# Start-up ordering on the scalar engine between the forget-gate logit matmuls and the first rounded weight halves in `whi`

A Trainium2 kernel in raw Bass, reviewed for correctness before it was run.

## The reference

~~~python
import math
import jax, jax.numpy as jnp
from jax import lax
import numpy as np
D_MODEL = 2048
BATCH = 1
SEQ = 256
DEPTH = 1
N_META = 16
BLOCK_Q = 128
ROPE_THETA = 500000.0
EPS = 1e-6
N_DIFF_HEADS = 8
DIFF_HEAD_DIM = 64
DIFF_V_DIM = 2 * DIFF_HEAD_DIM
DIFF_ROT_DIM = DIFF_HEAD_DIM // 4
N_FOX_HEADS = 8
FOX_HEAD_DIM = 128
N_BRANCH = 2
DIFF_QK_W = N_DIFF_HEADS * 2 * DIFF_HEAD_DIM
DIFF_V_W = N_DIFF_HEADS * DIFF_V_DIM
FOX_W = N_FOX_HEADS * FOX_HEAD_DIM
W_IN_SPLITS = (DIFF_QK_W, DIFF_QK_W, DIFF_V_W, FOX_W, FOX_W, FOX_W, N_FOX_HEADS, D_MODEL, D_MODEL)
W_IN_COLS = sum(W_IN_SPLITS)
PEER_HEADS = 8
PEER_N_KEYS = 128
PEER_N_EXPERTS = PEER_N_KEYS * PEER_N_KEYS
PEER_KEY_DIM = 128
PEER_HALF = PEER_KEY_DIM // 2
PEER_TOPK = 16
PEER_CHUNK = 128
kernel_name = 'hybrid_diff_fox_peer_meta'
def rms_norm(x, g):
    x32 = x.astype(jnp.float32)
    y = x32 * lax.rsqrt(jnp.mean(x32 * x32, axis=-1, keepdims=True) + EPS)
    return (y * g.astype(jnp.float32)).astype(x.dtype)
def rope_tables(length, rot_dim):
    inv = ROPE_THETA ** (-jnp.arange(0, rot_dim, 2, dtype=jnp.float32) / rot_dim)
    ang = jnp.arange(length, dtype=jnp.float32)[:, None] * inv[None, :]
    return jnp.cos(ang), jnp.sin(ang)
def partial_rope(x, cos, sin):
    half = cos.shape[-1]
    r = 2 * half
    shape = (1, cos.shape[0]) + (1,) * (x.ndim - 3) + (half,)
    c, s = cos.reshape(shape), sin.reshape(shape)
    xr = x[..., :r].astype(jnp.float32)
    x1, x2 = xr[..., :half], xr[..., half:]
    rot = jnp.concatenate([x1 * c - x2 * s, x2 * c + x1 * s], axis=-1).astype(x.dtype)
    return jnp.concatenate([rot, x[..., r:]], axis=-1)
def block_ranges(length):
    n_blocks = (length - N_META) // BLOCK_Q
    return [(0, N_META)] + [(N_META + i * BLOCK_Q, N_META + (i + 1) * BLOCK_Q) for i in range(n_blocks)]
def causal_mask(lo, hi):
    qpos = jnp.arange(lo, hi)
    kpos = jnp.arange(hi)
    return kpos[None, :] <= qpos[:, None]
def diff_attention(q1, q2, k1, k2, v, lam):
    scale = DIFF_HEAD_DIM ** -0.5
    outs = []
    for lo, hi in block_ranges(q1.shape[1]):
        mask = causal_mask(lo, hi)
        def probs(q, k):
            s = jnp.einsum('bqhd,bkhd->bhqk', q[:, lo:hi], k[:, :hi]).astype(jnp.float32) * scale
            return jax.nn.softmax(jnp.where(mask, s, -jnp.inf), axis=-1)
        p = probs(q1, k1) - lam * probs(q2, k2)
        outs.append(jnp.einsum('bhqk,bkhd->bqhd', p.astype(v.dtype), v[:, :hi]))
    return jnp.concatenate(outs, axis=1)
def forgetting_attention(q, k, v, cum_logf):
    scale = FOX_HEAD_DIM ** -0.5
    outs = []
    for lo, hi in block_ranges(q.shape[1]):
        mask = causal_mask(lo, hi)
        s = jnp.einsum('bqhd,bkhd->bhqk', q[:, lo:hi], k[:, :hi]).astype(jnp.float32) * scale
        s = s + cum_logf[:, :, lo:hi, None] - cum_logf[:, :, None, :hi]
        p = jax.nn.softmax(jnp.where(mask, s, -jnp.inf), axis=-1)
        outs.append(jnp.einsum('bhqk,bkhd->bqhd', p.astype(v.dtype), v[:, :hi]))
    return jnp.concatenate(outs, axis=1)
def split_cols(y, sizes):
    points, acc = [], 0
    for sz in sizes[:-1]:
        acc += sz
        points.append(acc)
    return jnp.split(y, points, axis=-1)
def peer(h, w_query, sub_keys, expert_u, expert_v):
    b, length, d = h.shape
    t = h.reshape(b * length, d)
    n_tok = t.shape[0]
    q = (t @ w_query).reshape(n_tok, PEER_HEADS, 2, PEER_HALF)
    s = jnp.einsum('thcd,hcnd->thcn', q, sub_keys).astype(jnp.float32)
    v1, i1 = lax.top_k(s[:, :, 0], PEER_TOPK)
    v2, i2 = lax.top_k(s[:, :, 1], PEER_TOPK)
    cand = (v1[..., :, None] + v2[..., None, :]).reshape(n_tok, PEER_HEADS, PEER_TOPK * PEER_TOPK)
    best, j = lax.top_k(cand, PEER_TOPK)
    e_idx = (jnp.take_along_axis(i1, j // PEER_TOPK, axis=-1) * PEER_N_KEYS
             + jnp.take_along_axis(i2, j % PEER_TOPK, axis=-1))
    gate = jax.nn.softmax(best, axis=-1)
    pad = (-n_tok) % PEER_CHUNK
    tp = jnp.pad(t, ((0, pad), (0, 0))).reshape(-1, PEER_CHUNK, d)
    ep = jnp.pad(e_idx, ((0, pad), (0, 0), (0, 0))).reshape(-1, PEER_CHUNK, PEER_HEADS, PEER_TOPK)
    gp = jnp.pad(gate, ((0, pad), (0, 0), (0, 0))).reshape(-1, PEER_CHUNK, PEER_HEADS, PEER_TOPK)
    def chunk(args):
        tc, ec, gc = args
        u_sel = expert_u[ec]
        a = jax.nn.gelu(jnp.einsum('cd,chkd->chk', tc, u_sel).astype(jnp.float32), approximate=False)
        w = (gc * a).astype(tc.dtype)
        return jnp.einsum('chk,chkd->cd', w, expert_v[ec])
    out = lax.map(chunk, (tp, ep, gp))
    return out.reshape(-1, d)[:n_tok].reshape(b, length, d)
def setup_inputs(seed: int = 0) -> dict:
    key = jax.random.key(seed)
    ks = jax.random.split(key, 24)
    f32 = jnp.float32
    nrm = lambda k, shape, sc: jax.random.normal(k, shape, f32) * sc
    L_ = DEPTH
    return {
        'x': nrm(ks[0], (BATCH, SEQ, D_MODEL), 1.0),
        'meta_tokens': nrm(ks[1], (N_META, D_MODEL), 1.0),
        'norm_mix_g': 1.0 + nrm(ks[2], (L_, D_MODEL), 0.02),
        'w_in': nrm(ks[3], (L_, D_MODEL, W_IN_COLS), D_MODEL ** -0.5),
        'b_forget': 2.0 + nrm(ks[4], (L_, N_FOX_HEADS), 0.5),
        'b_gate': nrm(ks[5], (L_, N_BRANCH, D_MODEL), 0.02),
        'diff_q_norm_g': 1.0 + nrm(ks[6], (L_, DIFF_HEAD_DIM), 0.02),
        'diff_k_norm_g': 1.0 + nrm(ks[7], (L_, DIFF_HEAD_DIM), 0.02),
        'fox_q_norm_g': 1.0 + nrm(ks[8], (L_, FOX_HEAD_DIM), 0.02),
        'fox_k_norm_g': 1.0 + nrm(ks[9], (L_, FOX_HEAD_DIM), 0.02),
        'lambda_q1': nrm(ks[10], (L_, DIFF_HEAD_DIM), 0.1),
        'lambda_k1': nrm(ks[11], (L_, DIFF_HEAD_DIM), 0.1),
        'lambda_q2': nrm(ks[12], (L_, DIFF_HEAD_DIM), 0.1),
        'lambda_k2': nrm(ks[13], (L_, DIFF_HEAD_DIM), 0.1),
        'diff_subln_g': 1.0 + nrm(ks[14], (L_, DIFF_V_DIM), 0.02),
        'w_branch_diff': nrm(ks[15], (L_, DIFF_V_W, D_MODEL), DIFF_V_W ** -0.5),
        'w_branch_fox': nrm(ks[16], (L_, FOX_W, D_MODEL), FOX_W ** -0.5),
        'w_out': nrm(ks[17], (L_, D_MODEL, D_MODEL), D_MODEL ** -0.5),
        'norm_peer_g': 1.0 + nrm(ks[18], (L_, D_MODEL), 0.02),
        'peer_w_query': nrm(ks[19], (L_, D_MODEL, PEER_HEADS * PEER_KEY_DIM), D_MODEL ** -0.5),
        'peer_sub_keys': nrm(ks[20], (L_, PEER_HEADS, 2, PEER_N_KEYS, PEER_HALF), PEER_HALF ** -0.5),
        'peer_expert_u': nrm(ks[21], (L_, PEER_N_EXPERTS, D_MODEL), D_MODEL ** -0.5),
        'peer_expert_v': nrm(ks[22], (L_, PEER_N_EXPERTS, D_MODEL), PEER_HEADS ** -0.5),
    }
def reference(x, meta_tokens, norm_mix_g, w_in, b_forget, b_gate, diff_q_norm_g, diff_k_norm_g,
              fox_q_norm_g, fox_k_norm_g, lambda_q1, lambda_k1, lambda_q2, lambda_k2, diff_subln_g,
              w_branch_diff, w_branch_fox, w_out, norm_peer_g, peer_w_query, peer_sub_keys,
              peer_expert_u, peer_expert_v):
    b = x.shape[0]
    meta = jnp.broadcast_to(meta_tokens.astype(x.dtype)[None], (b, N_META, D_MODEL))
    h_res = jnp.concatenate([meta, x], axis=1)
    length = h_res.shape[1]
    cos, sin = rope_tables(length, DIFF_ROT_DIM)
    for l in range(DEPTH):
        h = rms_norm(h_res, norm_mix_g[l])
        dq, dk, dv, fq, fk, fv, f_logit, g_a, g_b = split_cols(h @ w_in[l], W_IN_SPLITS)
        dq = partial_rope(rms_norm(dq.reshape(b, length, N_DIFF_HEADS, 2, DIFF_HEAD_DIM), diff_q_norm_g[l]), cos, sin)
        dk = partial_rope(rms_norm(dk.reshape(b, length, N_DIFF_HEADS, 2, DIFF_HEAD_DIM), diff_k_norm_g[l]), cos, sin)
        dv = dv.reshape(b, length, N_DIFF_HEADS, DIFF_V_DIM)
        lam_init = 0.8 - 0.6 * math.exp(-0.3 * l)
        lam = (jnp.exp(jnp.sum(lambda_q1[l].astype(jnp.float32) * lambda_k1[l].astype(jnp.float32)))
               - jnp.exp(jnp.sum(lambda_q2[l].astype(jnp.float32) * lambda_k2[l].astype(jnp.float32)))
               + lam_init)
        o_diff = diff_attention(dq[..., 0, :], dq[..., 1, :], dk[..., 0, :], dk[..., 1, :], dv, lam)
        o_diff = rms_norm(o_diff, diff_subln_g[l]) * (1.0 - lam_init)
        y_diff = o_diff.reshape(b, length, DIFF_V_W) @ w_branch_diff[l]
        fq = rms_norm(fq.reshape(b, length, N_FOX_HEADS, FOX_HEAD_DIM), fox_q_norm_g[l])
        fk = rms_norm(fk.reshape(b, length, N_FOX_HEADS, FOX_HEAD_DIM), fox_k_norm_g[l])
        fv = fv.reshape(b, length, N_FOX_HEADS, FOX_HEAD_DIM)
        log_f = jax.nn.log_sigmoid((f_logit + b_forget[l]).astype(jnp.float32))
        cum_logf = jnp.transpose(jnp.cumsum(log_f, axis=1), (0, 2, 1))
        o_fox = forgetting_attention(fq, fk, fv, cum_logf)
        y_fox = o_fox.reshape(b, length, FOX_W) @ w_branch_fox[l]
        merged = jax.nn.sigmoid(g_a + b_gate[l, 0]) * y_diff + jax.nn.sigmoid(g_b + b_gate[l, 1]) * y_fox
        h_res = h_res + merged @ w_out[l]
        h2 = rms_norm(h_res, norm_peer_g[l])
        h_res = h_res + peer(h2, peer_w_query[l], peer_sub_keys[l], peer_expert_u[l], peer_expert_v[l])
    return h_res[:, N_META:]
_drawn_inputs = setup_inputs
def setup_inputs(seed=0):
    import zlib
    import numpy as np
    out = dict(_drawn_inputs(seed))
    spreads = {}
    factors = {'b_gate': 5.61,
     'diff_q_norm_g': 3.004,
     'diff_k_norm_g': 3.153,
     'fox_q_norm_g': 17.527,
     'fox_k_norm_g': 18.597,
     'lambda_q1': 6.328,
     'diff_subln_g': 9.302,
     'norm_peer_g': 11.389}
    for name, (base, spread) in spreads.items():
        noise = np.random.default_rng([zlib.crc32(name.encode()), seed]).standard_normal(out[name].shape)
        drawn = base * np.exp(spread * noise) if base else spread * noise
        out[name] = __import__('jax').numpy.asarray(drawn.astype(out[name].dtype))
    for name, factor in factors.items():
        out[name] = (out[name] * factor).astype(out[name].dtype)
    return out
~~~

## The kernel before

This version failed with a data race:

~~~text
RaceCondition: Single-core race (core 0)
WRITE(whi) without proper synchronization with prior op READ(whi) which is DVE instruction #3, but this WRITE is only synchronized with DVE instructions through #0.
Prior Instruction I-6252 : DVE TensorTensor wait:S[forget_weights_hi]>=1 out=[dt.float32r@whi_set+3200:[[4096, 128], [1, 128]]] in=[dt.float32@arena_set+12560:[[32768, 128], [1, 128]], dt.float32@whi_set+3072:[[4096, 128], [1, 128]]] op=AluOpType.subtract  update:S[forget_weights_lo]++1
Current Instruction I-2747 : ACT Activation wait:S[half_landed3]>=16 out=[dt.float32r@whi_set+3072:[[4096, 128], [1, 1024]]] in=[dt.float32@raw_set+3072:[[4096, 128], [1, 1024]], 0, 1, 0] func=ActivationFunctionType.Copy  update:S[hi_done]++1
~~~

Parts that the change does not touch are left out, as marked.

~~~python
import numpy as np
from contextlib import ExitStack
import concourse.bass as bass
from concourse import mybir
F32 = mybir.dt.float32
F32R = mybir.dt.float32r
U32 = mybir.dt.uint32
BF16 = mybir.dt.bfloat16
ACT = mybir.ActivationFunctionType
ALU = mybir.AluOpType
AX = mybir.AxisListType
ds = bass.ds
P = 128
D = 2048
KC = D // P
META = 16
T = 256
L = META + T
HEADS = 8
PER_HEAD = 10
NK = 128
TOPK = 16
NSEL = HEADS * TOPK
TD = 192
TS = T - TD
NS = TOPK // 2
ROWS = HEADS * NS
RING = 3
EPS = 1e-6
LAM_INIT = 0.2
HALF = 1024
NEG = -1e30
LOWEST = -3.0e38
B_W_IN = HEADS * PER_HEAD
B_BRANCH, B_OUT, B_QUERY, B_U, B_V = KC, KC, HEADS, NK, NK
F_BRANCH = B_W_IN
F_OUT = F_BRANCH + B_BRANCH
F_QUERY = F_OUT + B_OUT
F_U = F_QUERY + B_QUERY
F_V = F_U + B_U
BLOCKS = F_V + B_V
PIECES = [(0, 2), (2, 4), (4, 8), (8, 12), (12, 16)]
STARTS = {a: n for n, (a, b) in enumerate(PIECES)}
QK_AT = {"dq": (0, T), "dk": (T, L), "fq": (T + L, T), "fk": (2 * T + L, L)}
QK_W = 2 * (T + L)
PAIRS = (0, 2, 6, 7, 8, 9)
WIDES = (1, 3, 4, 5)
KEYS = (META + P, META + 2 * P)
SC_W = sum(KEYS)
CONSTS = [("mean2048", P), ("eps", 1), ("rope_cos", T + L), ("rope_sin", T + L), ("mask", SC_W), ("mean64", P),
          ("mean128", P), ("ident", P), ("one", 1), ("rows01", 3),
          ("iota16", TOPK), ("token", 2), ("coef", 4)]
FIRST_CONSTS = P + 1
FIRST_PARAMS = KC + KC * HEADS
PARAMS = [("g_mix", KC), ("w_forget", KC * HEADS), ("g_peer", KC), ("b_gate", 2 * KC), ("g_dq", 1), ("g_dk", 1), ("g_fq", 1), ("g_fk", 1),
# ... lines 56 to 116 left out
def hybrid_layer(nc, stream, u_cols, u_rows, v_rows, x_t, params, consts, h1_rows, gates_at, out):
    with ExitStack() as ctx:
        def sb(name, cols, dt=F32):
            return ctx.enter_context(nc.sbuf_tensor(name, [P, cols], dt))
        def sem(name):
            return ctx.enter_context(nc.semaphore(name))
# ... lines 123 to 128 left out
        psum = ctx.enter_context(nc.psum_tensor("psum", [P, 8 * 512], F32))
# ... lines 130 to 145 left out
        MID = NK * T // 2
# ... lines 147 to 158 left out
        C = {n: c_sb[:, a:a + w] for n, (a, w) in c_at.items()}
# ... lines 160 to 238 left out
        W = arena[:, 0:NK * TD].rearrange("p (c t) -> p c t", c=NK)
# ... lines 240 to 247 left out
        W_AT = (2 * KC * T, 0)
# ... lines 249 to 253 left out
        TURN = 15
        ROUTES = 2 * HEADS
        BEFORE = 12
# ... lines 257 to 274 left out
        ROUTE_STEPS = {m: [(t, k) for t in range(ROUTES) for k in range(8) if route_at(t, k) == m]
                       for m in range(-BEFORE, 2 * B_U)}
        GATE_STEPS = {route_at(t, 7) + 3: t for t in range(ROUTES)}
        ROW_STEPS = {row_at(n): n for n in range(2 * ROWS)}
        assert len(ROW_STEPS) == 2 * ROWS
        h1_low, h1_high, res, low_rows = arena[:, D:2 * D], arena[:, 2 * D:3 * D], got[0], got[1]
        U_BANKS = (0, 1, 2, 3)
# ... lines 282 to 296 left out
        normed, split_hi, split_lo = sem("normed"), sem("x_hi_done"), sem("x_lo_done")
        forget_ps, forget_e = sem("forget_logits"), sem("forget_ln")
        forget_abs, cum_done, cum_moved, lam_dots, lam_exp = (
            sem("forget_abs"), sem("cum_done"), sem("cum_moved"), sem("lambda_dots"), sem("lambda_exp"))
# ... lines 301 to 423 left out
        def _(pe):
# ... lines 425 to 470 left out
            for k in range(KC):
                if k in STARTS:
                    pe.wait_ge(split_lo, STARTS[k] + 1)
                for n, (w, x) in enumerate(((wf_hi, xhi), (wf_hi, xlo), (wf_lo, xhi))):
                    last = mm(psum[0:HEADS, 6 * 512:6 * 512 + L], w[:, k * HEADS:(k + 1) * HEADS], x[:, k, :],
                              start=k == 0 and n == 0, stop=k == KC - 1 and n == 2)
            last.then_inc(forget_ps, 1)
            pe.wait_ge(first_loaded, 16)
            for n in range(4):
# ... lines 480 to 498 left out
                    if p == 2:
                        pe.wait_ge(bank_free, i * PER_HEAD + 4)
                        pe.wait_ge(o_ready, i * 2 + 1)
                        mm(bank(2, 0, T), C["mean64"], sq("dq"), start=True, stop=True)
                        mm(bank(3, 0, L), C["mean64"], sq("dk"), start=True, stop=True).then_inc(head_ms, 1)
                    if p == 4:
                        pe.wait_ge(bank_free, i * PER_HEAD + 6)
                        mm(bank(2, T, T), C["mean128"], sq("fq"), start=True, stop=True)
                        mm(bank(4, 0, L), C["mean128"], sq("fk"), start=True, stop=True).then_inc(head_ms, 1)
                    if p == 5:
                        pe.wait_ge(roped, i + 1)
                        for c, b in enumerate((3, 6)):
                            r = slice(64 * c, 64 * c + 64)
                            for n, keys in enumerate(KEYS):
                                last = mm(bank(b, n * KEYS[0], keys), piece("dq", n * P, P)[r], piece("dk", 0, keys)[r],
                                          start=True, stop=True)
                        last.then_inc(scored, 1)
                    if p == 6:
                        pe.wait_ge(head_normed, i * 2 + 2)
                        pe.wait_ge(cum_fixed, i + 1)
                        for n, keys in enumerate(KEYS):
                            acc = bank(4, n * KEYS[0], keys)
                            mm(acc, piece("fq", n * P, P), piece("fk", 0, keys), start=True, stop=False)
                            last = mm(acc, cum_q[:, n * P:(n + 1) * P], cum_k[:, 0:keys], start=False, stop=True)
                        last.then_inc(scored, 1)
                    if p in (5, 6):
                        j, b = p - 5, (7, 5)[p - 5]
                        pe.wait_ge(bank_free, i * PER_HEAD + p + 2)
                        nc.tensor.transpose(psum[0:META, b * 512:b * 512 + P], vT[j][:, 0:META], C["ident"])
                        for n in range(2):
                            last = nc.tensor.transpose(bank(b, P + n * P, P), vT[j][:, META + n * P:META + (n + 1) * P],
                                                       C["ident"])
                        last.then_inc(vt_done, 1)
                    if p in (7, 8):
                        j, b = p - 7, (3, 4)[p - 7]
                        pe.wait_ge(prob_ready, i * 2 + j + 1)
                        src = prob[0 if j == 0 else 2]
                        for n in range(2):
                            a = n * KEYS[0]
                            nc.tensor.transpose(psum[0:META, b * 512 + n * P:b * 512 + (n + 1) * P],
                                                src[:, a:a + META], C["ident"])
                            nc.tensor.transpose(bank(b, T + n * P, P), src[:, a + META:a + META + P], C["ident"])
                        if j == 0:
                            pe.wait_ge(v_ready, i * 2 + 1)
                        last = nc.tensor.transpose(bank(7, 384, P) if j == 0 else bank(6, 0, P),
                                                   src[:, KEYS[0] + META + P:SC_W], C["ident"])
                        last.then_inc(pt_done, 1)
                    if p in (8, 9):
                        j = p - 8
                        pe.wait_ge(pt_ready, i * 2 + j + 1)
                        pe.wait_ge(o_ready, i * 2 + j + 1)
                        pe.wait_ge(v_ready, i * 2 + j + 1)
                        if j:
                            mm(bank(7, 0, T), C["mean128"], o_sq, start=True, stop=True).then_inc(o_ms, 1)
                        mm(bank(2, j * T, T), v[j][:, 0:P], pT[j][:, 0:T], start=True, stop=False)
                        mm(bank(2, j * T, T), v[j][:, P:2 * P], pT[j][:, T:2 * T], start=False, stop=False)
                        mm(bank(2, j * T + P, P), v[j][:, 2 * P:3 * P], pT[j][:, 2 * T:2 * T + P],
                           start=False, stop=True).then_inc(pv_done, 1)
            hi, both = [yhi[:, k, :] for k in range(KC)], [y_both[:, k] for k in range(KC)]
            def branch_block(i, q, split):
                pe.wait_ge(bank_free, i * 2 + (F_BRANCH + q + 1))
                base = i * 4 + 2 * F_BRANCH
                pair_half(base, 2 * q, 2 + q % 2, both[0:8], hi[0:8], True, True, split[0])
                pair_half(base, 2 * q + 1, q % 2, both[8:16], hi[8:16], True, True, split[1])
            branch_block(0, 0, ({0: 6, 2: 7, 4: 8}, {0: 9, 4: 10}))
            branch_block(0, 1, ({}, {}))
            with pe.Fori(0, B_BRANCH // 2 - 1) as i:
                for q in range(2, 4):
                    branch_block(i, q, ({}, {}))
            def h1_square(k, n, start, stop):
                pe.wait_ge(sq_done, n)
                return mm(bank(7, 0, T), C["mean2048"], h2_sq[:, ds(k, 1), :].rearrange("p a t -> p (a t)"),
                          start=start, stop=stop, skip_group_check=True)
            for q in range(2):
                pair_block(2 * F_OUT, 2 * q, F_OUT + q + 1, q, both, hi, None if q else 10)
            h1_square(0, 5, True, False)
            with pe.Fori(0, B_OUT // 2 - 1) as i:
                for q in range(2, 4):
                    pair_block(i * 4 + 2 * F_OUT, 2 * q, i * 2 + (F_OUT + q + 1), q - 2, both, hi)
                    h1_square(i * 2 + (q - 1), i * 2 + (q + 4), False, False)
            h1_square(KC - 1, KC + 4, False, True).then_inc(ms_done, 1)
            def h1_to_rows(b, at, first, end):
                for k in range(first, end):
                    last = nc.tensor.transpose(bank(at, (k - first) * P, P), h1T[:, k, b * P:(b + 1) * P], C["ident"])
                last.then_inc(rows_ps, 1)
            pe.wait_ge(bank_free, 2 + F_QUERY)
            h1_to_rows(1, 0, KC // 2, KC)
            h1_to_rows(0, 2, 0, KC)
            pe.wait_ge(std_done, 2)
            h1_to_rows(1, 6, 0, KC // 2)
            pe.wait_ge(rows_act, 1)
            hi, both = [zhi[:, k] for k in range(KC)], [z_all[:, :, k] for k in range(KC)]
            def head_scores(h):
                pe.wait_ge(bank_free, 2 + F_QUERY + h + 1)
                if h:
                    pe.wait_ge(scores_sb, h)
                for b in range(2):
                    for c in range(2):
                        r = slice(64 * c, 64 * c + 64)
                        last = mm(score_bank(h, c)[:, b * NK:(b + 1) * NK], qT[r, h, b * P:(b + 1) * P],
                                  C["sub_keys"][r, h * NK:(h + 1) * NK], start=True, stop=True)
                last.then_inc(key_scores, 1)
            for q in range(B_QUERY):
                pair_block(2 * F_QUERY, 2 * q, F_QUERY + q + 1, q % 2, both, hi, None if q else 15)
                if q == 1:
                    pe.wait_ge(rows_act, 2)
                    pe.wait_ge(x_doubled, 1)
                if q:
                    head_scores(q - 1)
                if q == 1:
                    for k in range(KC):
                        last = nc.tensor.transpose(bank(4, k * P, P), x_twice[:, k].rearrange("p r t -> p (r t)"), C["ident"])
                    last.then_inc(x_rows_ps, 1)
            def low(q, c):
                return lows[q % 2][:, c // 8, c % 8 * P:(c % 8 + 1) * P]
            def expert_block(base, b, q):
                hi_w, at = whi[:, q % 2 * D:(q % 2 + 1) * D], U_BANKS[q]
                if b in (2, 3):
                    pe.wait_ge(scores_sb, HEADS)
                else:
                    pe.wait_ge(bank_free, base + b + 1 - (2 if b > 3 else 0))
                pe.wait_ge(hi_done, base * 2 + 2 * b + 2)
                for c in range(KC):
                    mm(bank(at, 0, 2 * TD), hi_w[:, c * P:(c + 1) * P], z_all[:, :, c, 0:TD // TS, :], start=c == 0, stop=False)
                pe.wait_ge(lo_done, base * 2 + 2 * b + 2)
                for c in range(KC):
                    last = mm(bank(at, 0, TD), low(q, c), zhi[:, c, 0:TD // TS, :], start=False, stop=c == KC - 1)
                last.then_inc(half_done, 2)
            for b in range(4):
                expert_block(F_U, b, b)
                if b == 0:
                    head_scores(HEADS - 1)
            with pe.Fori(0, B_U // 4 - 1) as i:
                for q in range(4):
                    expert_block(i * 4 + F_U, 4 + q, q)
            def value_block(base, c, first, last_one=False):
                q = c % 2
                hi_w = whi[:, q * D:(q + 1) * D]
                def part(b, j, at, weights, low_part, begin, end):
                    for n in range(2):
                        src = lows[q][:, j, n * 512:(n + 1) * 512] if low_part else hi_w[:, (2 * j + n) * 512:(2 * j + n + 1) * 512]
                        last = mm(at[:, (b * 4 + j * 2 + n) * 512:(b * 4 + j * 2 + n + 1) * 512], weights, src,
                                  start=begin, stop=end, skip_group_check=True)
                    return last
                pe.wait_ge(w_hi, base + c + 1)
                pe.wait_ge(hi_done, base * 2 + 2 * F_V + 2 * c + 2)
                if first:
                    pe.wait_ge(bank_free, F_V)
                part(0, 0, psum, Whi[q][:, 0:P], False, first, False)
                if first:
                    pe.wait_ge(bank_free, 2 + F_V)
                part(0, 1, psum, Whi[q][:, 0:P], False, first, False)
                pe.wait_ge(w_lo, base + c + 1)
                if first:
                    pe.wait_ge(row_used, ROWS)
                for j in range(2):
                    part(0, j, psum, Wlo[q][:, 0:P], False, False, False)
                    part(1, j, psum, Wboth[q], False, first, False)
                pe.wait_ge(lo_done, base * 2 + 2 * F_V + 2 * c + 2)
                for j in range(2):
                    last = part(1, j, psum[0:TS, :], Whi[q][:, P:TD], True, False, True)
                    if last_one:
                        last.then_inc(low_products, 1)
                for j in range(2):
                    part(0, j, psum, Whi[q][:, 0:P], True, False, True).then_inc(half_done, 1)
            value_block(0, 0, True)
            value_block(0, 1, False)
            with pe.Fori(0, B_V // 2 - 2) as i:
                for q in range(2):
                    value_block(i * 2, 2 + q, False)
            value_block(0, B_V - 2, False)
            value_block(0, B_V - 1, False, True)
        @block.scalar
        def _(act):
            A = nc.scalar.activation
            ch = Chain(act, act_s)
            eps = C["eps"]
            def x_hi(c):
                act.wait_ge(x_loaded[c], 16)
                for k in range(4 * c, 4 * c + 4):
                    last = A(xhi[:, k, :], xT[:, k, :], ACT.Copy, scale=C["g_mix"][:, k:k + 1])
                    if k + 1 in [b for _, b in PIECES]:
                        last.then_inc(split_hi, 1)
            def x_square(c):
                A(hn[:, 4 * c:4 * c + 4, :], xT[:, 4 * c:4 * c + 4, :], ACT.Square).then_inc(sq_done, 1)
            act.wait_ge(few_loaded, 16)
            x_hi(0)
            A(wf_hi, C["w_forget"], ACT.Copy).then_inc(wf_split, 1)
            x_square(0)
            x_hi(1)
            x_square(1)
            x_hi(2)
            x_square(2)
            hi_half(act, 0, 0)
            x_hi(3)
            x_square(3)
            hi_half(act, 0, 1)
            act.wait_ge(first_loaded, 16)
            A(scal[:, 8:9], C["eps"], ACT.Sqrt)
            hi_half(act, 0, 2)
            hi_half(act, 0, 3)
            act.wait_ge(ms_done, 1)
            A(rstd0, bank(7, 0, L), ACT.Sqrt, bias=eps).then_inc(std_done, 1)
            act.nop().then_inc(bank_free, 2)
            act.nop().then_inc(o_ready, 1)
            def forget_act():
                act.wait_ge(lam_dots, 1)
                A(scal[:, 4:6], scal[:, 2:4], ACT.Exp).then_inc(lam_exp, 1)
                act.wait_ge(forget_abs, 1)
                ch.link(A(fg[2][0:HEADS, :], fg[1][0:HEADS, :], ACT.Exp))
                A(fg[3][0:HEADS, :], fg[2][0:HEADS, :], ACT.Ln, bias=C["one"][0:HEADS, 0:1]).then_inc(forget_e, 1)
            act.wait_ge(padding_set, 1)
            def head(i, first=False):
                names = ["dq", "dk", "fq", "fk"]
                for p in range(PER_HEAD):
                    if p == 9:
                        act.wait_ge(half_done, i * 20 + 2 * p + 1)
                        hi_half(act, i * 20, 2 * p + 4)
                        A(sm[:, 18:19], C["eps"], ACT.Sqrt)
                    act.wait_ge(half_done, i * 20 + 2 * p + 2)
                    if p in (0, 2):
                        at, n = QK_AT[names[p]]
                        A(qk_raw[:, at:at + n], bank(p % 2, T, T), ACT.Copy).then_inc(low_copied, 1)
                    elif p > 5:
                        g = i * 4 + (p - 6)
                        A(gates[:, ds(g, 1), :].rearrange("p a t -> p (a t)"), bank(p % 2, T, T),
                          ACT.Copy).then_inc(low_copied, 1)
                    if p == 9:
                        act.wait_ge(o_ms, i + 1)
                        A(o_std, bank(7, 0, T), ACT.Sqrt, bias=eps).then_inc(o_std_done, 1)
                    for j in range(2):
                        if (p, j) != (9, 0):
                            hi_half(act, i * 20, 2 * p + 4 + j)
                    if p in PAIRS:
                        act.wait_ge(low_added, i * len(PAIRS) + (PAIRS.index(p) + 1))
                    else:
                        act.wait_ge(wide_scaled, i * len(WIDES) + (WIDES.index(p) + 1))
                    if p < 4:
                        at, n = QK_AT[names[p]]
                        A(qk_sq[:, at:at + n], qk_raw[:, at:at + n], ACT.Square).then_inc(bank_free, 1)
                    else:
                        act.nop().then_inc(bank_free, 1)
                    if p == 1 and first:
                        forget_act()
                    if p == 3:
                        act.wait_ge(cum_moved, 32 * HEADS)
                        first, second, minus = (C["rows01"][0:2, n:n + 1] for n in range(3))
                        A(cum_q[0:2, :], cum_rows[0:2, ds(i * L + META, T)], ACT.Identity, scale=first, bias=second)
                        A(cum_k[0:2, :], cum_rows[0:2, ds(i * L, L)], ACT.Identity, scale=minus,
                          bias=first).then_inc(cum_fixed, 1)
                    if p == 4:
                        act.wait_ge(head_normed, i * 2 + 1)
                        for a, b in ((0, 32), (32, 0), (64, 96), (96, 64)):
                            last = A(rope_a[a:a + 32, :], qk[b:b + 32, 0:T + L], ACT.Copy)
                        last.then_inc(rot_done, 1)
                    if p in (2, 4):
                        q, k = (("dq", "dk"), ("fq", "fk"))[p // 2 - 1]
                        act.wait_ge(head_ms, i * 2 + p // 2)
                        at, n = QK_AT[q]
                        A(qk_std[:, at:at + n], bank(2, 0 if p == 2 else T, T), ACT.Sqrt, bias=eps)
                        at, n = QK_AT[k]
                        A(qk_std[:, at:at + n], bank(3 if p == 2 else 4, 0, L), ACT.Sqrt,
                          bias=eps).then_inc(head_std, 1)
                    if p in (5, 6):
                        j, b = p - 5, (7, 5)[p - 5]
                        act.wait_ge(vt_done, i * 2 + j + 1)
                        A(v[j][0:META, 0:P], psum[0:META, b * 512:b * 512 + P], ACT.Copy)
                        A(v[j][:, P:3 * P], bank(b, P, 2 * P), ACT.Copy).then_inc(v_ready, 1)
                        for c in ((0, 1), (2,))[j]:
                            act.wait_ge(masked, i * 3 + c + 1)
                            for n, keys in enumerate(KEYS):
                                s = prob[c][:, n * KEYS[0]:n * KEYS[0] + keys]
                                last = A(s, s, ACT.Exp, scale=-1.0, bias=neg_max[:, 2 * c + n:2 * c + n + 1],
                                         accum_out=zsum[:, 2 * c + n:2 * c + n + 1])
                            last.then_inc(exped, 1)
                    if p in (8, 9):
                        j = p - 8
                        act.wait_ge(pv_done, i * 2 + j + 1)
                        if j == 0:
                            A(o_sq, bank(2, 0, T), ACT.Square)
                        A(oT[:, ds(i, 1), j, :].rearrange("p a t -> p (a t)"), bank(2, j * T, T),
                          ACT.Copy).then_inc(o_ready, 1)
            head(0, True)
            with act.Fori(0, HEADS - 1) as j:
                head(j + 1)
            act.wait_ge(o_ready, 2 * HEADS + 1)
            for a, b in PIECES:
                if a == HEADS:
                    act.wait_ge(heads_normed, HEADS)
                A(yhi[:, a:b, :], oT[:, a % HEADS:a % HEADS + b - a, 0 if a >= HEADS else 1, :],
                  ACT.Copy).then_inc(split_hi, 1)
            def sigmoids(i, q):
                for n in range(2):
                    g = gates[:, ds(i * 2 + q + KC * n, 1), :].rearrange("p a t -> p (a t)")
                    last = A(g, g, ACT.Sigmoid, bias=C["b_gate"][:, ds(i * 2 + q + KC * n, 1)])
                last.then_inc(sig_done, 1)
            def branch_low(i, m):
                q, j = m // 2, m % 2
                act.wait_ge(bank_free, i * 2 + (F_BRANCH + q + 2))
                A(br[j], bank(2 * (1 - j) + q, T, T), ACT.Copy).then_inc(low_copied, 1)
            def branch_hi(i, m):
                act.wait_ge(half_done, i * 4 + (2 * F_BRANCH + m + 1))
                branch_low(i, m)
                hi_half(act, i * 4 + 2 * F_BRANCH, m + 4)
            last = B_BRANCH // 2 - 1
            with act.Fori(0, last) as i:
                for q in range(2):
                    sigmoids(i, q)
                    branch_hi(i, 2 * q)
                    branch_hi(i, 2 * q + 1)
            for q in range(2):
                sigmoids(last, q)
            for m in range(3):
                branch_hi(last, m)
            for a, b in PIECES:
                if a == HEADS:
                    act.wait_ge(half_done, 2 * F_OUT)
                    branch_low(last, 3)
                act.wait_ge(bank_free, 2 + F_BRANCH + b)
                A(yhi[:, a:b, :], merged[:, a:b, :], ACT.Copy).then_inc(split_hi, 1)
            hi_half(act, last * 4 + 2 * F_BRANCH, 7)
            A(scal[:, 8:9], C["one"][:, 0:1], ACT.Sqrt)
            with act.Fori(0, B_OUT // 2) as i:
                for q in range(2):
                    for j in range(2):
                        act.wait_ge(half_done, i * 4 + (2 * F_OUT + 2 * q + j + 1))
                        if j:
                            act.wait_ge(bank_free, i * 2 + (F_OUT + q + 3))
                            A(h2_sq[:, ds(i * 2 + q, 1), :], h1T[:, ds(i * 2 + q, 1), :], ACT.Square
                              ).then_inc(sq_done, 1)
                        hi_half(act, i * 4 + 2 * F_OUT, 2 * q + 4 + j)
            act.wait_ge(ms_done, 2)
            A(rstd2, bank(7, 0, T), ACT.Sqrt, bias=eps).then_inc(std_done, 1)
            act.wait_ge(rows_ps, 1)
            A(rows[:, D + HALF:2 * D], bank(0, 0, HALF), ACT.Copy).then_inc(rows_act, 1)
            for a, b in PIECES:
                act.wait_ge(normed, b)
                A(zhi[:, a:b], h2[:, a:b, :].rearrange("p k (g t) -> p k g t", t=TS), ACT.Copy).then_inc(split_hi, 1)
            act.wait_ge(rows_ps, 3)
            A(rows[:, 0:D], bank(2, 0, D), ACT.Copy)
            A(rows[:, D:D + HALF], bank(6, 0, HALF), ACT.Copy).then_inc(rows_act, 1)
            act.wait_ge(rows_act, 2)
            act.dma_start(h1_rows, rows).then_inc(rows_out, 16)
            act.wait_ge(normed, KC)
            A(x_twice, spread(h2[:, :, TD:T].unsqueeze(2), 2, 2), ACT.Copy).then_inc(x_doubled, 1)
            def head_scores(h):
                act.wait_ge(key_scores, h + 1)
                if h == 0:
                    act.wait_ge(split_lo, 20)
                if h == 3:
                    act.wait_ge(x_rows_ps, 1)
                for c in range(2):
                    last = A(st[:, h, :, c, :], score_bank(h, c).rearrange("p (b n) -> p b n", b=2), ACT.Copy)
                last.then_inc(scores_sb, 1)
            def route_scores(t):
                act.wait_ge(scores_sb, t // 2 + 1)
                act.wait_ge(sc_taken, t + 1)
                A(sc, st[:, t // 2, 1 - t % 2, :, :], ACT.Copy).then_inc(sc_ready, 1)
            def route_gates(t):
                act.wait_ge(best_ready, t + 1)
                A(gate_exp, best, ACT.Exp, bias=neg_best, accum_out=gate_sum[:, 0:1]).then_inc(best_exp, 1)
            for q in range(B_QUERY):
                act.wait_ge(half_done, 2 * F_QUERY + 2 * q + 2)
                A(qT[:, q, :], bank(q % 2, T, T), ACT.Copy).then_inc(low_copied, 1)
                for j in range(2):
                    hi_half(act, 2 * F_QUERY, 2 * q + 4 + j)
                if q:
                    head_scores(q - 1)
                if q == 1:
                    route_scores(0)
                if q == 3:
                    route_scores(1)
                if q == 4:
                    route_gates(0)
            route_gates(1)
            route_scores(2)
            def one_weight(chunk):
                return W[:, ds(chunk, 1), :].rearrange("p a t -> p (a t)")
            act.wait_ge(zeroed, 16 * HEADS)
            def gelu(n):
                act.wait_ge(bank_free, F_U + n + 3)
                A(one_weight(n), one_weight(n), ACT.Gelu)
            def route_helps(n):
                for t in range(2, ROUTES):
                    if t > 2 and n == max(0, route_at(t, 0) // 2 - 2):
                        route_scores(t)
                    if n == route_at(t, 5) // 2 + 1:
                        route_gates(t)
            def weight_hi(chunk, q):
                act.wait_ge(scaled, chunk + 1)
                A(Whi[q], one_weight(chunk), ACT.Copy)
                A(Wagain[q], one_weight(chunk)[:, P:TD], ACT.Copy).then_inc(w_hi, 1)
            for n in range(B_U):
                if n == B_U - 1:
                    weight_hi(0, 0)
                act.wait_ge(half_done, 2 * F_U + 2 * n + 2)
                if n == 0:
                    head_scores(HEADS - 1)
                if n == B_U - 1:
                    act.wait_ge(scattered[0], 16 * TOPK * (HEADS - 2))
                A(one_weight(n), bank(U_BANKS[n % 4], TD, TD), ACT.Copy).then_inc(low_part, 1)
# ... lines 900 to 981 left out
        def _(dve):
            V = nc.vector
# ... lines 984 to 1016 left out
            def forget_log():
                dve.wait_ge(forget_ps, 1)
                ch.link(V.tensor_tensor(z, psum[0:HEADS, 6 * 512:6 * 512 + L], rstd0[0:HEADS, :], ALU.mult))
                ch.link(V.tensor_scalar(z, z, C["b_forget"][0:HEADS, :], None, ALU.add))
# ... lines 1021 to 1344 left out
def lay_out(inputs):
# ... lines 1346 to 1377 left out
    put("g_dq", np.tile(inputs["diff_q_norm_g"][0][half], 2)[:, None])
    put("g_dk", np.tile(inputs["diff_k_norm_g"][0][half], 2)[:, None])
# ... lines 1380 to 1388 left out
def kernel(**inputs):
# ... lines 1390 to 1394 left out
    aps = {n: nc.dram_tensor(n, a.shape, F32, kind="ExternalInput").ap() for n, a in arrays.items()}
    h1_rows = nc.dram_tensor("h1_rows", (P, 2 * D), F32, kind="Internal").ap()
    gates_at = nc.dram_tensor("gates", (P, NK, TD), F32, kind="Internal").ap()
    out = nc.dram_tensor("out", (T, D), F32, kind="ExternalOutput").ap()
# ... lines 1399 to 1402 left out
~~~

## The change

The forget-gate weights are split into a rounded part `wf_hi` and a remainder `wf_lo`, which sit for a short while in the last quarter of the weight buffer `whi`. The scalar engine later fills that quarter with the fourth half of the streamed weights. The change makes it wait until the forget-gate logits have been accumulated, so that both borrowed pieces have been read before they are replaced.

~~~diff
--- before.py
+++ after.py
@@ -695,8 +695,9 @@
             hi_half(act, 0, 1)
             act.wait_ge(first_loaded, 16)
             A(scal[:, 8:9], C["eps"], ACT.Sqrt)
             hi_half(act, 0, 2)
+            act.wait_ge(forget_ps, 1)
             hi_half(act, 0, 3)
             act.wait_ge(ms_done, 1)
             A(rstd0, bank(7, 0, L), ACT.Sqrt, bias=eps).then_inc(std_done, 1)
             act.nop().then_inc(bank_free, 2)
~~~

## The check

The check is the build for the chip, then a run in the instruction-level simulator with its race detector on. The run must end, and the outputs must be finite and agree with the reference within bounds. The ways it can end:

A. it passes
B. a data race: two accesses to the same memory (SBUF, PSUM or DRAM) that nothing orders, a PSUM bank conflict among them
C. a semaphore race: a wait that different increments can meet, or an increment or clear that is not ordered with a wait and can change what the wait sees
D. deadlock or hang: instructions wait on each other for ever, whether the build finds the cycle, the simulator stops, or the run times out
E. NaN or inf turns up in an output or on the way
F. wrong values: finite, but they differ from the reference by more than the check allows
G. a read of memory that was never written or still holds another tile's data, or an access out of bounds
H. the build refuses the kernel: no space, an operand or instruction that the hardware rules do not allow, or a check of the builder such as low-precision accumulation
I. the chip stops the program with an error

## The review, before the run

**The reported conflict.** The DVE subtract reads `whi+3072` (128 columns, `wf_hi`) and writes `whi+3200` (128 columns, `wf_lo`). The ACT copy writes `whi+3072` for 1024 columns, which is `hi_half(act, 0, 3)`. Before the change that copy waited only for `half_landed3`, a DMA semaphore, so it was ordered against neither DVE nor PE.

**Does the new wait cover every reader?** `wf_hi` and `wf_lo` have two readers: the DVE subtract, and the PE loop over `((wf_hi, xhi), (wf_hi, xlo), (wf_lo, xhi))`.
- PE: `last.then_inc(forget_ps, 1)` sits on the final matmul, k = 15 and n = 2. The Trainium skill's TensorE page says that matmuls start and end in program order. One increment there therefore covers all 48 matmuls.
- DVE: the order is transitive. The subtract increments `forget_weights_lo`, PE must have that result before it uses `wf_lo`, and ACT now follows PE. The PE wait itself is in omitted lines. If it were missing, PE's read of `wf_lo` would be a race of its own. PE also waits for `split_lo` up to 5, which probably passes DVE instruction #3 as well.
- The earlier ACT write of `wf_hi` is on the same engine, and the chain through DVE and PE now orders it too.

**Placement.** Halves 0, 1 and 2 fill columns 0 to 3071, and the borrowed pieces end at 3327, inside quarter 3 only. The wait stands directly before the one copy that overlaps them. Half 7 is the next use of that quarter. It is written at p = 1, j = 1, after `half_done` has reached 4, as before.

**Deadlock.** ACT now stalls for PE before it has issued half 3, the `std_done` square root, two `bank_free` increments and one `o_ready` increment. PE's forget loop shows waits only on `split_lo`, with values 1 to 5. Those need `split_hi`, and ACT has finished `x_hi(0)` to `x_hi(3)` by then. `wf_split` was also raised early. PE's `pe.wait_ge(first_loaded, 16)` comes after the forget increment, and ACT's own wait on it is already past. `ms_done` is awaited by ACT only after half 3, and the visible PE code places the following work after the forget loop.

A cycle would need the producer of `split_lo` to wait for the fourth `hi_done`, or for another increment that ACT makes after the new wait, before its last x piece, or PE to wait for `hi_done` >= 4 or such an increment before the end of the forget loop. ACT issues `x_hi(3)` ahead of halves 1, 2 and 3, so a matching order on the other engine has no such wait. Those lines are omitted, and this is the main deadlock doubt.

**Semaphore counts.** `forget_ps` is raised once in the shown code, outside any loop. ACT and DVE both wait for 1, and neither wait consumes it. `hi_done` keeps its order and count; only its fourth increment is later.

**PSUM.** The logits use bank 6, partitions 0 to 7, columns 0 to 271. DVE reads them after `forget_ps`. ACT's new wait touches no bank.

**Numerics and build.** No operand, shape or dtype changes. Half 3 receives the same data. The old overwrite could have damaged the logits, and that path is closed. One more semaphore wait adds no memory.

**Least trust.** The earlier run stopped very early, so later overlays have not been shown to be clean in this version. `w_forget` itself sits in the arena at 12560. Its readers are the ACT split and the DVE subtract, and later reuse of that range comes under projections that depend on `split_lo`. A second unordered pair elsewhere is the likeliest failure, ahead of an unseen wait on `hi_done`.

Chances: A 0.68, B 0.16, C 0.02, D 0.07, E 0.01, F 0.03, G 0.02, H 0.01, I 0.00.

Forecast: A.

## The result

The version failed with a semaphore race.

~~~text
SemaphoreRace: Activation (I-2802) increments semaphore 110:bank_free from 6 to 7 and is not ordered after PE (I-1168)'s wait for it >= 6, which can be met by Activation (I-2792) (incremented it to 6) and also by this update: on hardware the wait may pass after either.
~~~

## The repair

A later version passed the same check. Against the failing version:

~~~diff
--- before.py
+++ after.py
@@ -731,18 +731,20 @@
                         if (p, j) != (9, 0):
                             hi_half(act, i * 20, 2 * p + 4 + j)
                     if p in PAIRS:
                         act.wait_ge(low_added, i * len(PAIRS) + (PAIRS.index(p) + 1))
                     else:
                         act.wait_ge(wide_scaled, i * len(WIDES) + (WIDES.index(p) + 1))
                     if p < 4:
                         at, n = QK_AT[names[p]]
                         A(qk_sq[:, at:at + n], qk_raw[:, at:at + n], ACT.Square).then_inc(bank_free, 1)
+                    elif p == 4:
+                        A(sm[:, 19:20], C["eps"], ACT.Copy).then_inc(bank_free, 1)
                     else:
                         act.nop().then_inc(bank_free, 1)
                     if p == 1 and first:
                         forget_act()
                     if p == 3:
                         act.wait_ge(cum_moved, 32 * HEADS)
                         first, second, minus = (C["rows01"][0:2, n:n + 1] for n in range(3))
                         A(cum_q[0:2, :], cum_rows[0:2, ds(i * L + META, T)], ACT.Identity, scale=first, bias=second)
                         A(cum_k[0:2, :], cum_rows[0:2, ds(i * L, L)], ACT.Identity, scale=minus,
~~~

## Why

**Which increments the message names.** `bank_free` starts with `act.nop().then_inc(bank_free, 2)`. Then `head(0, True)` adds one per `p`: p = 0 makes it 3, p = 1 makes it 4, p = 2 makes it 5, p = 3 makes it 6, p = 4 makes it 7. So the update to 6 is the p = 3 activation:

`A(qk_sq[:, at:at + n], qk_raw[:, at:at + n], ACT.Square).then_inc(bank_free, 1)`

The update from 6 to 7 is p = 4, which takes the other branch:

`act.nop().then_inc(bank_free, 1)`

These are I-2792 and I-2802, both Activation.

**Why they are not in order.** The Square's increment fires when the activation completes. The Trainium skill's PSUM page says that a nop is a sequencer instruction, that it waits only for earlier instructions to be dispatched, and that an increment on a trailing nop is therefore not a completion signal. Nothing visible between the two makes ACT wait for the p = 3 Square. The waits there are on `cum_moved`, on `half_done` for block 4, on `wide_scaled`, and whatever `hi_half` holds.

So the nop may increment while the Square is still running. The count then goes 5 to 6 through the nop, and a PE wait for 6 passes before the Square has finished.

**What that wait protects.** The printed PE wait with value 6 in the first head is `pe.wait_ge(bank_free, i * PER_HEAD + 6)` under `if p == 4`. The matmuls behind it read `sq("fq")` and `sq("fk")`. The `fk` squares are what the p = 3 Square writes.

ACT orders itself behind that wait only later in its p = 4 pass, through `act.wait_ge(head_ms, i * 2 + p // 2)`, which comes after the nop. Block waits in the omitted PE lines may also use the value 6, so the identity of I-1168 is not settled. The fault is the same either way.

**Why only p = 4.** From p = 5 to p = 9, nop follows nop on one sequencer. From p = 9 to the next head's p = 0, an activation follows a nop. The step from p = 3 to p = 4 is the only place in the printed code where a nop's increment of `bank_free` follows an activation's increment of it. It recurs in every head.

**The repair.** It gives p = 4 its own branch:

`A(sm[:, 19:20], C["eps"], ACT.Copy).then_inc(bank_free, 1)`

The increment now rides on an engine instruction. ScalarE's queue is strict FIFO, so this Copy follows the Square; with their increments in that order, which the passing check accepts, a count of 6 means that the Square is done. On that footing it is a cure, not only a quieter check. The copied value itself is not what helps.

The step from activation to nop moves to p = 4 and p = 5. There ACT issues the rope copies (`rot_done`) and the square roots (`head_std`) after the Copy, and waits for `head_ms` and `wide_scaled` before the p = 5 nop. `head_ms` puts that nop behind PE's printed wait for 6. A DVE chain from `rot_done` or `head_std` to `wide_scaled` would prove the Copy complete. That chain is in omitted lines; the passing run fits it but does not show it.

**What has nothing to do with it.** `act.wait_ge(forget_ps, 1)` did not cause this fault. The nop and the Square are the same before the change, and the repair leaves the new wait in place. The `whi` race no longer appears in the message, and the check then reported this second fault.

## On a chip

Yes, it can do harm: if the nop's increment lands before the p = 3 Square completes, PE may compute the `fk` mean square from squares not yet written, giving wrong normalised keys without an error. This rests on the Trainium skill's PSUM page, which says that a nop's increment can fire while the earlier engine instruction is in flight, and on the code. No run on a chip is shown, and the waits on `half_done` and `wide_scaled` in between may make the window rare.

## The review in hindsight

The review was right about the change itself: `forget_ps` covers the readers of `wf_hi` and `wf_lo`, and the later version keeps that wait and passes.

It went wrong in scope. Under "Semaphore counts" it followed only `forget_ps` and `hi_done`. `bank_free` appears only in the deadlock paragraph, as "two `bank_free` increments" that ACT issues late. Whether the many later increments of `bank_free` arrive in program order was not examined.

It also wrote that "later overlays have not been shown to be clean in this version". That saw correctly that the earlier run had stopped before most of the code, but it placed most of the untested risk in memory. B received 0.16 and C 0.02.

Printed code was enough to find the suspect step. In `head`, `if p < 4` increments on a Square and `else` increments on `act.nop()`, both on one semaphore. Counting gives 6 for the Square at p = 3 and 7 for the nop at p = 4, and PE waits for `i * PER_HEAD + 6` before reading `sq("fk")`. The next question is what makes the nop wait for the Square, and no visible line does.

## What to carry to other kernels

When a counting semaphore is raised partly by engine instructions and partly by nops on the same engine, check each place where a nop's increment follows an engine instruction's. The nop may count first, so a wait for the earlier value can pass too soon. Attach the increment to an instruction of that engine and then check the next nop after it in the same way, or find the wait that proves the earlier one complete. After a fix for a fault that stopped a run early, review the semaphores of the code that had not yet been reached as well as its buffers.
